# A change to a kernel

A Trainium2 kernel in raw Bass. Each change is traced through the code before it is run; then its result is given, and at the end why.

## The inputs

From the reference program:

~~~python
D_MODEL = 1024
BATCH = 1
SEQ = 1024
DEPTH = 2
MIX_WIDTH = D_MODEL
A_WIDTH = MIX_WIDTH // 2
B_WIDTH = MIX_WIDTH - A_WIDTH
A_HEADS = 4
A_V_HEAD = A_WIDTH // A_HEADS
A_QK_HEAD = A_V_HEAD // 2
B_HEAD = 64
B_Q_HEADS = B_WIDTH // B_HEAD
B_KV_HEADS = 2
B_REP = B_Q_HEADS // B_KV_HEADS
GRID_W = 64
ROPE_THETA = 10000.0
NUM_BUCKETS = 32
MAX_DISTANCE = 128
Q_BLOCK = 128
EPS = 1e-6
SPLIT_SIZES = [A_WIDTH, A_WIDTH, A_WIDTH, A_WIDTH,
               B_WIDTH, B_KV_HEADS * B_HEAD, B_KV_HEADS * B_HEAD, B_WIDTH]
IN_COLS = sum(SPLIT_SIZES)
SPLIT_POINTS = [int(v) for v in np.cumsum(SPLIT_SIZES)[:-1]]
D_MIX = D_MODEL
A_WIDTH_2 = D_MIX // 2
A_GROUPS = 8
A_GDIM = A_WIDTH_2 // A_GROUPS
CHUNK = 128
B_HEADS = 8
HEAD_DIM = (D_MIX - A_WIDTH_2) // B_HEADS
B_WIDTH_2 = B_HEADS * HEAD_DIM
IDX_HEADS = 8
IDX_DIM = HEAD_DIM
TOPK_MAX = 256
LN_EPS = 1e-5
ALPHA = (2.0 * DEPTH) ** 0.25
BETA = (8.0 * DEPTH) ** -0.25
D_IN = sum(SPLITS)
_drawn_inputs = setup_inputs
def setup_inputs(seed=0):
    out = dict(first_inputs(seed))
    for name, value in second_inputs(seed + 1).items():
        if name != "x":
            out[name + "_2"] = value
    return out
def setup_inputs(seed=0):
    import zlib
    import numpy as np
    out = dict(_drawn_inputs(seed))
    spreads = {}
    factors = {'q_norm_g': 8.0,
     'k_norm_g': 8.0,
     'v_norm_g_2': 31.692,
     'v_norm_b_2': 29.407,
     'b_spatial_2': 8.0}
    for name, (base, spread) in spreads.items():
        noise = np.random.default_rng([zlib.crc32(name.encode()), seed]).standard_normal(out[name].shape)
        drawn = base * np.exp(spread * noise) if base else spread * noise
        out[name] = __import__('jax').numpy.asarray(drawn.astype(out[name].dtype))
    for name, factor in factors.items():
        out[name] = (out[name] * factor).astype(out[name].dtype)
    return out
~~~

## The kernel

This version passes the check below. Parts that the changes do not touch are left out, as marked.

~~~python
import math
from contextlib import ExitStack
import numpy as np
import concourse.bass as bass
from concourse import mybir
ALU = mybir.AluOpType
ACT = mybir.ActivationFunctionType
F32 = mybir.dt.float32
F32R = mybir.dt.float32r
I32 = mybir.dt.int32
BF16 = mybir.dt.bfloat16
I16 = mybir.dt.int16
U16 = mybir.dt.uint16
AX = mybir.AxisListType.X
P = 128
BANK = 512
D = 1024
S = 1024
T = S // P
K = D // P
HALF = S // BANK
DEPTH = 2
HD = 64
A_HEADS = 4
# ... lines 25 to 33 left out
EARLY = 2
_named = {}
def unique(name):
    _named[name] = _named.get(name, 0) + 1
    return name if _named[name] == 1 else f"{name}_{_named[name]}"
class Phase:
    stale = []
    def __init__(self, nc, joins=None, continued=False):
        self.nc, self.joins, self.continued = nc, joins, continued
        self.ctx = joins.ctx if joins else ExitStack()
        self.sems = joins.sems if joins else []
# ... lines 45 to 68 left out
class Seam:
    def __init__(self, ph, pv_done, products, o_read, y_done, pairs, mixed, gates, scored, scores, turned, turns, read_last):
        self.ph, self.pv_done, self.products, self.o_read = ph, pv_done, products, o_read
# ... lines 72 to 82 stand in the diff
class IndexSeam:
    def __init__(self, ph, hi_done, lo_done, turned, stacks, sc_done, units, relued, summed, rows, cut):
        self.ph, self.hi_done, self.lo_done, self.turned, self.stacks = ph, hi_done, lo_done, turned, stacks
        self.sc_done, self.units, self.relued, self.summed, self.rows, self.cut = sc_done, units, relued, summed, rows, cut
# ... lines 87 to 96 left out
    def __init__(self, eng, sem):
        self.eng, self.sem, self.n = eng, sem, 0
# ... lines 99 to 103 left out
    rows = S // HD
# ... lines 105 to 110 left out
    ss = np.stack([-s, s], axis=-1).reshape(S, HD)
# ... lines 112 to 129 left out
def build(nc, a, out):
    with ExitStack() as ctx:
        def sb(name, shape, dt=F32, c=ctx):
            return c.enter_context(nc.sbuf_tensor(unique(name), shape, dt))
        ps = ctx.enter_context(nc.psum_tensor("ps", [P, 8, BANK], F32))
        ident = sb("ident", [P, P])
        ones_mean = sb("ones_mean", [P, P])
        nhalf = sb("nhalf", [P, 1])
        env = dict(ps=ps, ident=ident, ones_mean=ones_mean, nhalf=nhalf, sb=sb,
                   xcur=nc.dram_tensor("xcur", [S, D], F32, kind="Internal").ap(),
                   bias_rows=nc.dram_tensor("bias_rows", [A_HEADS, 2 * S], F32, kind="Internal"),
                   bias_tiles=nc.dram_tensor("bias_tiles", [A_HEADS * P, 2 * S - P], F32, kind="Internal").ap(),
                   gates=nc.dram_tensor("gates", [2, 8, P, BANK], F32, kind="Internal").ap(),
# ... lines 143 to 149 left out
        first = ctx.enter_context(ExitStack())
        env["cos_sin"] = sb("cos_sin_t", [P, T, 2, HD], c=first)
        hs = ExitStack()
        hh, hl = both_halves(nc, hs)
        early = early_chunks(nc, a, hs, "w_in", 0, 2048)
# ... lines 155 to 163 left out
def opening_phase(nc, a, env, x_from, gain_cols, hh, hl, early):
# ... lines 165 to 171 left out
    Q = T // 2
    with ExitStack() as c:
        def sb(name, shape, dt=F32):
            return c.enter_context(nc.sbuf_tensor(unique(name), shape, dt))
        onehot = sb("onehot", [NUM_BUCKETS, 2 * S])
        relb = sb("relb", [NUM_BUCKETS, A_HEADS])
        rows = sb("rows", [A_HEADS, 2 * S])
# ... lines 179 to 194 left out
        ss = sb("n_ss", [P, T])
        var = sb("n_var", [P, T])
        rstd = sb("n_rstd", [P, T])
        ps, ident, nhalf = env["ps"], env["ident"], env["nhalf"]
# ... lines 199 to 342 left out
                step(nc.vector.tensor_tensor(env["neg_lam"][:, :], dots[:, :, 1], dots[:, :, 0], ALU.subtract))
# ... lines 344 to 348 left out
class Early:
    def __init__(self, nc, tile, weights, both):
        self.weights, self.tile, self.both, self.begun = weights, tile, both, ()
        self.hi, self.lo = both[:, 0, :, :], both[:, 1, :, :]
        self.more = []
        self.slots = [(tile[:, i, :], nc.alloc_semaphore(unique("early_in"))) for i in range(EARLY)]
# ... lines 355 to 369 left out
    def arrived(self, eng, ch, w_in, size):
        if ch < EARLY:
            eng.wait_ge(self.slots[ch][1], 16)
        elif ch < self.loaded():
# ... lines 374 to 388 stand in the diff
    items = [(bq, 8, 0), (bkv, 2, 1)]
    units = [(t, j) for t in range(T) for j in range(2)]
    def opens(g):
        return K * (g + 1) + R - 1
    SQUARES, POWER = opens(BKV), opens(BKV) + 4
    turns_at = {ch: t for t, ch in enumerate([28, 29, 30, 31, 32, 33, 34, 36])}
# ... lines 395 to 400 stand in the diff
        th = sb("p_tanh", [P, 2, BANK])
        ada_w = sb("ada_w", [P, 2, BANK])
        ada_acc = sb("ada_acc", [P, 2, BANK])
        tabs = sb("r_tabs", [P, T, 2, 2, HD])
# ... lines 405 to 432 stand in the diff
                    g, k = divmod(ch, K)
                    if ch >= R + SPLIT:
                        sp.wait_ge(lo_done, ch - R + 1 - SPLIT)
                    c0, n = columns[g]
                    if ch >= early.loaded():
                        sp.dma_start(raw(ch)[:, 0:n], a["w_in"][l, k * P:(k + 1) * P, c0:c0 + n]).then_inc(w_in[ch % R], 16)
                    for i, gate in enumerate(gates):
                        if ch == opens(gate) + R:
                            for b in range(8):
                                sp.wait_ge(dve_emptied, dve_base[gate] + b + 1)
                                sp.dma_start(env["gates"][i, b], into[gate][:, b, :]).then_inc(gate_out, 16)
                if l == 0:
                    src = env["bias_rows"].ap()
                    shifted = bass.AP(tensor=src.tensor, offset=P - 1, ap=[[2 * S, A_HEADS], [-1, P], [1, 2 * S - P]])
                    sp.dma_start(env["bias_tiles"].rearrange("(h p) m -> h p m", p=P),
                                 shifted).then_inc(env["bias_ready"], 16)
                sp.wait_ge(gate_out, 16 * 16)
            @ph.block.scalar
            def _(act):
                def split(ch):
                    n = columns[ch // K][1]
                    early.arrived(act, ch, w_in, R)
                    if ch >= R:
# ... lines 456 to 462 stand in the diff
                        if g in gates:
                            u = tanh_base[g] + b
                            act.wait_ge(bank_done, early.made(8 * g + 7, b))
                            if u >= 2:
# ... lines 467 to 475 stand in the diff
                        act.wait_ge(ada_used, u - 1)
# ... lines 477 to 507 left out
            def _(dve):
                step = Steps(dve, own)
                def split(ch):
                    n = columns[ch // K][1]
                    dve.wait_ge(hi_done, ch + 1 - SPLIT)
                    if ch >= R:
                        dve.wait_ge(bank_done, early.made(ch - R, 7))
# ... lines 515 to 521 stand in the diff
                        if g in gates:
                            u = tanh_base[g] + b
# ... lines 524 to 532 stand in the diff
                    dve.wait_ge(ada_in[u % 2], 16 * (u // 2 + 1))
# ... lines 534 to 541 left out
                def tables(j):
                    gain = qk_gain[:, j, :]
# ... lines 544 to 601 left out
            def _(pe):
                for ch in range(C):
# ... lines 604 to 608 left out
                    for b in range(8):
                        if ch < EARLY and b in early.begun:
                            continue
# ... lines 612 to 618 stand in the diff
                            terms = [(w_h[:, f], hh[:, k, tok]), (w_h[:, f], hl[:, k, tok]), (w_l[:, f], hh[:, k, tok])]
                        else:
                            tok = slice(b * P, (b + 1) * P)
                            s_h, s_l = hh[:, k, tok], hl[:, k, tok]
                            o = ps[:, b, 0:n]
                            terms = [(s_h, w_h[:, 0:n]), (s_h, w_l[:, 0:n]), (s_l, w_h[:, 0:n])]
                        for i, (lhs, rhs) in enumerate(terms):
                            mm = nc.tensor.matmul(o, lhs, rhs, start=(k == 0 and i == 0), stop=(k == K - 1 and i == 2))
                        mm.then_inc(bank_done, 1)
def heads_phase(nc, env, tag, groups, queries, group_of, y_of, bias=None, load=(), ahead=(), gating=(), host=None):
    causal = bias is not None
    ps, ident = env["ps"], env["ident"]
    QB, RING, SLOTS, NS = 4, 16, 4, 4
    NP = len(group_of)
    NB, NSB, NG = 2 * T * NP, 4 * NP, len(groups)
    TURN, READ = 8, 13
    def query_tile(g):
        at = g % (2 * T) // 2
# ... lines 637 to 639 left out
    def half_of(n):
        return 1 - n // 2 % 2 if causal else n // 2 % 2
# ... lines 642 to 650 left out
        return sum(keys(g) for g in range(slot))
# ... lines 652 to 662 left out
    START, END = -5, NB + 14
    plan = {g: [] for g in range(START, END + 1)}
    for z, (_, at) in enumerate(stacks):
# ... lines 666 to 671 left out
    order = [e for g in range(START, END + 1) for e in plan[g]]
    number = {e: i for i, e in enumerate(order)}
    rank = {e: i for i, e in enumerate([e for e in order if e[0] == "attn"])}
    moved = {e: i + 1 for i, e in enumerate([e for e in order if e[0] == "stack"])}
    last_tile = [number["attn", n, tiles(n) - 1] + 1 for n in range(NSB)]
    last_rank = [rank["attn", n, tiles(n) - 1] + 1 for n in range(NSB)]
    stack_of = {what: z for z, (what, _) in enumerate(stacks)}
    with ExitStack() as c:
        def sb(name, shape, dt=F32):
            return c.enter_context(nc.sbuf_tensor(unique(tag + name), shape, dt))
# ... lines 682 to 691 stand in the diff
            vv = [at_host("values", [P, T, P], o, F32R) for o in values_at]
            stg = [at_host("stage", [P, T, 2 * HD], o) for o in stage_at]
            pr = [at_host("prob", [P, S], o)[:, :] for o in row_at]
            o_hi, o_lo = [at_host(name, [P, BANK], biases + o * S) for name, o in (("o_hi", 12), ("o_lo", 14))]
            ath, atl = host.ath, host.atl
            small = host.small
            zero, nm, sums, rr = small[:, 0:1], small[:, 8:8 + NS], small[:, 16:16 + NS], small[:, 24:24 + NS]
        else:
            key_st = [sb("key_stack", [P, 2, S], F32R) for _ in range(NG)]
            query_st = [sb("query_stack", [P, 2, S], F32R) for _ in range(2)]
            vv = [sb("values", [P, T, P], F32R) for _ in range(NG)]
            ath = sb("attn_t_hi", [P, SLOTS, BANK], F32R)
            atl = sb("attn_t_lo", [P, SLOTS, BANK], F32R)
            o_hi, o_lo = sb("o_hi", [P, BANK]), sb("o_lo", [P, BANK])
# ... lines 706 to 712 left out
        steps = host.steps if host else [lambda eng: iter(())] * 4
        alone = host.alone if host else 0
# ... lines 715 to 717 left out
        def scale_of(z):
            return 1.0 if stacks[z][0][0] == "k" else HD ** -0.5
        def bank(e):
            return 4 + number[e] % (2 if host and number[e] < 4 else 3)
# ... lines 722 to 732 left out
        with Phase(nc, joins=host.ph if host else None, continued=True) as ph:
# ... lines 734 to 757 left out
            def _(act):
                def take(e):
                    act.wait_ge(turned, number[e] + 1)
                    if e[0] == "stack":
# ... lines 762 to 769 left out
                        nc.scalar.activation(stack(z)[:, 0, side * BANK:(side + 1) * BANK], ps[:, bank(e), :], ACT.Copy,
                                             scale=scale_of(z)).then_inc(stk_hi, 1)
                        return
                    kk, lo = rank[e], tile_lo(e[1], e[2])
                    if kk >= SLOTS:
                        act.wait_ge(pv_done, kk - SLOTS + 1)
                    elif host:
                        act.wait_ge(host.pv_done, host.products)
                    nc.scalar.activation(ath[:, kk % SLOTS, lo:], ps[:, bank(e), lo:], ACT.Copy).then_inc(th_done, 1)
                def exponent(g):
                    act.wait_ge(shifted, g + 1)
                    if g >= NS:
                        act.wait_ge(recip, g - NS + 1)
                    nc.scalar.activation(prob(g), prob(g), ACT.Exp, bias=nm[:, g % NS:g % NS + 1], scale=-1.0,
# ... lines 784 to 790 stand in the diff
                                         groups[i][0].unsqueeze(2).broadcast_to([P, T, 2, HD]), ACT.Copy).then_inc(staged, 1)
                before = steps[0](act)
                for _ in range(alone):
                    next(before)
                for g in range(START, END + 1):
# ... lines 796 to 907 left out
            def _(pe):
# ... lines 909 to 976 left out
                before = steps[3](pe)
                for _ in range(2 * alone):
                    next(before)
                for g in range(START, END + 1):
                    next(before, None)
                    next(before, None)
                    for e in plan.get(g - 2, []):
                        product(e)
                    if g % 2 and 0 <= g + 1 < NB:
                        scores(g + 1)
                    for e in plan[g]:
# ... lines 988 to 1009 stand in the diff
        return rank["attn", n, T - 1] + 1
    def due(g, delay):
        n, i = divmod(g - delay, QB)
        return n if i == 0 and 0 <= n < NSB else None
    with ExitStack() as c:
# ... lines 1015 to 1023 stand in the diff
        atl = sb("attn_t_lo", [P, SLOTS, BANK], F32R)
        guest_small = sb("guest_small", [P, 32])
# ... lines 1026 to 1029 left out
        sq4 = sb("o_sums_sq", [P, QB])
        var4 = sb("o_var", [P, QB])
# ... lines 1032 to 1045 stand in the diff
            bias_in, gate_in = ph.sems_of("a_bias_in", 2), ph.sems_of("a_gate_in", A_HEADS)
            def bank(e):
                return 4 + number[e] % 2
            def score_bank(g):
                return 4 if g < 6 and g % 2 else 0
            def scores_of(g, m):
                b = score_bank(g) + 2 * m
                return ps[:, b:b + 2, :].rearrange("p b n -> p (b n)")
            def row0(g):
# ... lines 1055 to 1062 stand in the diff
                    if h >= 2:
                        sp.wait_ge(shifted, 2 * T * (h - 1))
# ... lines 1065 to 1072 stand in the diff
                    what(i)
                for n in range(4, NSB):
                    gate(n)
# ... lines 1076 to 1088 stand in the diff
                    nc.scalar.activation(ath[:, kk % SLOTS, :], ps[:, bank(e), :], ACT.Copy).then_inc(th_done, 1)
                def read_out(n):
                    act.wait_ge(pv_done, multiplied_all(n))
                    if n >= 2:
                        act.wait_ge(y_done, n - 1)
                    nc.scalar.activation(osb[:, n % 2, :], ps[:, 6, :], ACT.Copy, scale=gain).then_inc(o_read, 1)
                    if n >= 1:
                        act.wait_ge(mean_done, n)
                    nc.scalar.activation(osq[:, :], ps[:, 6, :], ACT.Square).then_inc(o_read, 1)
                def exponents(g):
                    for m, row, out in ((0, row0(g), s0[:, g % NS0:g % NS0 + 1]),
# ... lines 1100 to 1103 left out
                        if m == 1 and g >= NS:
                            act.wait_ge(inverted, g - NS + 1)
                        nc.scalar.activation(row, row, ACT.Exp, bias=nm[:, g % NS, m:m + 1], scale=-1.0,
                                             accum_out=out).then_inc(exped, 1)
                for g in range(START, END + 1):
                    for e in plan.get(g - 1, []):
                        take(e)
                    if due(g, 11) is not None:
                        read_out(due(g, 11))
# ... lines 1113 to 1133 stand in the diff
                                            ath[:, kk % SLOTS, :].bitcast(F32), ALU.subtract).then_inc(tl_done, 1)
                def shift(g):
                    h, qb = divmod(g, T)
                    if qb == 0:
                        dve.wait_ge(bias_in[h % 2], 16 * (h // 2 + 1))
                    dve.wait_ge(scored, g + 1)
                    bias = bias_t[:, h % 2, (T - 1 - qb) * P:(T - 1 - qb) * P + S]
                    if g >= NS:
                        dve.wait_ge(exped, 2 * (g - NS + 1))
# ... lines 1143 to 1174 left out
                for g in range(START, END + 3):
# ... lines 1176 to 1181 left out
                    if due(g, 15) is not None:
                        scale_out(due(g, 15))
# ... lines 1184 to 1193 stand in the diff
                    pool.wait_ge(ratio_done, g + 1)
                    nc.gpsimd.tensor_scalar(row1(g), row1(g), ratio[:, g % NS:g % NS + 1], 1.0, ALU.mult,
                                            ALU.mult).then_inc(scaled, 1)
                    pool.wait_ge(scaled, g + 1)
                    nc.gpsimd.tensor_tensor(row0(g), row0(g), row1(g), ALU.add).then_inc(combined, 1)
                def root(n):
# ... lines 1200 to 1205 left out
                    for i in range(QB):
                        ins = nc.gpsimd.tensor_scalar(dg[:, i * P:(i + 1) * P], ident[:, :], var4[:, i:i + 1], 1.0,
# ... lines 1208 to 1219 stand in the diff
                    if due(g, 13) is not None:
                        root(due(g, 13))
                    if due(g, 15) is not None:
                        gate(due(g, 15))
                    yield
# ... lines 1225 to 1273 stand in the diff
                    for e in range(HALF):
                        k_cols = slice(e * BANK, (e + 1) * BANK)
# ... lines 1276 to 1283 stand in the diff
                    if n >= 1:
                        pe.wait_ge(o_scaled, n)
                    for i in range(QB):
                        mm = nc.tensor.matmul(ps[:, 7, i:i + 1], osq[:, i * P:(i + 1) * P], env["ones_mean"][:, 0:1],
                                              start=True, stop=True)
                    mm.then_inc(mean_done, 1)
# ... lines 1290 to 1293 left out
                for g in range(START, END + 3):
# ... lines 1295 to 1302 left out
                    yield
                    for e in plan.get(g, []):
# ... lines 1305 to 1311 stand in the diff
    ps, ident = env["ps"], env["ident"]
    rms = post[0] == "rms"
# ... lines 1314 to 1318 left out
    xt, yt, nt = late[0:4], late[4:6], late[6:8]
    with ExitStack() as c:
        def sb(name, shape, dt=F32):
            return c.enter_context(nc.sbuf_tensor(unique(name), shape, dt))
        wh = sb("o_w_hi", [P, K, D], F32R)
        wl = sb("o_w_lo", [P, K, D], F32R)
        ss = sb("o_ss", [P, 2, T])
        st = sb("o_st", [P, 2, 2, 2, 6])
        mv = sb("o_mv", [P, 2, T, 2])
        rstd = sb("o_rstd", [P, 2, T])
# ... lines 1329 to 1343 left out
            first_hi, first_lo = ph.sem("first_hi"), ph.sem("first_lo")
# ... lines 1345 to 1675 left out
def both_halves(nc, c):
    hh = c.enter_context(nc.sbuf_tensor(unique("hh"), [P, K, S], F32R, side="right"))
    hl = c.enter_context(nc.sbuf_tensor(unique("hl"), [P, K, S], F32R, side="right"))
# ... lines 1679 to 1683 left out
def opening_rows(nc, c, w_out):
    tile = c.enter_context(nc.sbuf_tensor(unique("o_raw"), [P, 2, D], F32, side="right"))
    return [(tile[:, i, :], w_out(i), nc.alloc_semaphore(unique("opened"))) for i in range(2)]
def first_layer(nc, a, env, l, hs, hh, hl, early, x_from, x_to):
    following = ExitStack()
# ... lines 1689 to 1705 stand in the diff
        rs = ExitStack()
        opening = opening_rows(nc, rs, w_out)
        seam = heads_phase(nc, env, "b_", [(bkv[:, :, i * HD:(i + 1) * HD], bkv[:, :, P + i * HD:P + (i + 1) * HD])
                                    for i in range(2)],
                    lambda p: bq[:, :, p * P:(p + 1) * P], [0, 0, 1, 1],
# ... lines 1711 to 1714 left out
        qs.close()
        if l == DEPTH - 1:
            scale, shift, centred = env["mod_cols"][:, 0, 1, :], env["mod_cols"][:, 0, 0, :], True
        else:
            scale, shift, centred = env["g_cols"][:, l + 1, :], None, False
# ... lines 1720 to 1726 stand in the diff
                      opened=[(tile, sem) for tile, _, sem in opening], early=early,
                      mod=0 if l == DEPTH - 1 else None, seam=seam)
    return following, hh, hl, early
def index_project_phase(nc, a, env, l, hh, hl, q_idx, kv, k_wide, v, v_mean, v_var, early):
    ps = env["ps"]
    R = 4
    Q_IDX, V, KEYS = range(3)
    columns = [[(2688, 512)], [(512, 512)], [(2048, 2 * HD), (3144, 2 * HD)]]
    width = [sum(n for _, n in parts) for parts in columns]
    into = {Q_IDX: [q_idx], V: [v], KEYS: [kv, k_wide]}
# ... lines 1737 to 1742 left out
    with ExitStack() as c:
        def sb(name, shape, dt=F32):
            return c.enter_context(nc.sbuf_tensor(unique(name), shape, dt))
# ... lines 1746 to 1873 left out
    ps, rope2 = env["ps"], env["rope2"]
    R = 3
    Q, GATE_B, GATE_A, U = range(4)
    columns = [1536, 2176, 1024, 0]
# ... lines 1878 to 1892 left out
        def sb(name, shape, dt=F32):
            return c.enter_context(nc.sbuf_tensor(unique(name), shape, dt))
# ... lines 1895 to 1898 left out
        kept = sb("select_kept", [P, 4])
# ... lines 1900 to 2198 left out
    ps, ident = env["ps"], env["ident"]
# ... lines 2200 to 2203 left out
        def sb(name, shape, dt=F32):
            return c.enter_context(nc.sbuf_tensor(unique(name), shape, dt))
# ... lines 2206 to 2211 left out
        rows = [(qb, 2 * p + m) for qb, p in units for m in range(2)]
        def stack(z, e):
            return k_st[:, e, :] if z == 0 else q_st[:, 2 * (z - 1) + e, :]
        def scale_of(z):
            return HD ** -0.5 if z else 1.0
# ... lines 2217 to 2314 left out
        def sb(name, shape, dt=F32, c=outer):
            return c.enter_context(nc.sbuf_tensor(unique(name), shape, dt))
# ... lines 2317 to 2358 left out
        hh, hl = both_halves(nc, following)
        early = None if last else early_chunks(nc, a, following, "w_in_2", l + 1, 2688)
        spare = sb("closing_rows", [P, 7, D])
        cols = env["mod_cols"][:, min(l + 1, DEPTH - 1), :, :]
# ... lines 2363 to 2401 left out
~~~

## The check

Each version is built for the chip and then run in the instruction-level simulator with its race detector on. The run must end, and the outputs must be finite and agree with the reference within bounds. A version can fail by a data race, a semaphore race, a deadlock, NaN or inf, wrong values, a read of memory that it has not written, or a refusal by the build. The simulator fills memory that was never written with NaN and refuses most reads of bytes that still belong to an earlier tile. The race detector takes semaphore waits and drains, with what follows from them, as order. Queue order serves between TensorE's matmuls and transposes, except in the row-tile case below; on another engine it does not order a compute instruction's write after an earlier compute instruction's read, whatever the distance. It also counts as data races, when nothing orders them, two engines on one PSUM bank and 32-partition quadrant, reads included; two matmuls from different row tiles of one tiling mode into one bank and quadrant; and two Pool instructions in which different Q7 cores both read or both write the same 16 partitions, the cores being counted from each operand's start partition. A wait on an engine's compute instruction covers its earlier compute instructions. Most reads of SBUF or PSUM bytes last written under another tensor's name are refused, padding included.

## Change 1, to the kernel above

~~~diff
--- before.py
+++ after.py
@@ -72,11 +72,11 @@
         self.scored, self.scores, self.turned, self.turns, self.read_last = scored, scores, turned, turns, read_last
         self.y_done, self.pairs, self.mixed, self.gates = y_done, pairs, mixed, gates
 class Host:
-    def __init__(self, ph, steps, alone, at, av_at, ath, atl, small, guest_lo, v_lo, scored, shifted, combined, turned,
+    def __init__(self, ph, steps, alone, at, av_at, ath, atl, small, guest_lo, two_heads, scored, shifted, combined, turned,
                  tl_done, pv_done, o_read, o_scaled, y_done, turns, products, rows, blocks, guest_rank):
         self.ph, self.steps, self.alone = ph, steps, alone
         self.at, self.av_at, self.ath, self.atl, self.small = at, av_at, ath, atl, small
-        self.guest_lo, self.v_lo, self.scored, self.shifted, self.combined = guest_lo, v_lo, scored, shifted, combined
+        self.guest_lo, self.two_heads, self.scored, self.shifted, self.combined = guest_lo, two_heads, scored, shifted, combined
         self.turned, self.tl_done, self.pv_done, self.o_read = turned, tl_done, pv_done, o_read
         self.o_scaled, self.y_done = o_scaled, y_done
         self.turns, self.products, self.rows, self.blocks, self.guest_rank = turns, products, rows, blocks, guest_rank
@@ -374,15 +374,15 @@
             eng.wait_ge(self.more[ch - EARLY][1], 16)
         else:
             eng.wait_ge(w_in[ch % size], 16 * (ch // size + (0 if ch % size < self.loaded() else 1)))
-def first_project_phase(nc, a, env, l, hh, hl, bq, bkv, aq, ak, av, cos_sin, qk_gain, early):
+def first_project_phase(nc, a, env, l, hh, hl, bq, bkv, aq, ak, rows_lo, v_lo, cos_sin, qk_gain, early):
     ps = env["ps"]
     R = 4
     BQ, BKV, GATE_A, GATE_B, AV, AQ, AK = range(7)
     columns = [(2048, 512), (2560, 256), (1536, 512), (2816, 512), (1024, 512), (0, 512), (512, 512)]
     G = len(columns)
     C = G * K
-    into = {BQ: bq, BKV: bkv, GATE_A: ak, GATE_B: aq, AV: av, AQ: aq, AK: ak}
-    gates = (GATE_A, GATE_B)
+    into = {BQ: bq, BKV: bkv, GATE_A: ak, GATE_B: aq, AQ: aq, AK: ak}
+    gates, heads_across = (GATE_A, GATE_B), (AQ, AK)
     NH = B_HEADS + 2
     ADA = [(g, k) for g in range(3 * D // BANK) for k in range(K)]
     ADA_FROM = 4
@@ -395,6 +395,7 @@
     with ExitStack() as c:
         def sb(name, shape, dt=F32):
             return c.enter_context(nc.sbuf_tensor(unique(name), shape, dt))
+        at = -(-nc.sbuf_base // 32) * 32
         raw = early.ring(sb("w_raw", [P, R - EARLY, BANK]), R)
         wh, wl = early.halves(sb("w_hi", [P, R - EARLY, BANK], F32R), sb("w_lo", [P, R - EARLY, BANK], F32R), R)
         SPLIT = early.split()
@@ -405,28 +406,42 @@
         sq = sb("r_sq", [P, 2, BANK])
         t1 = sb("r_t1", [P, BANK])
         t2 = sb("r_t2", [P, BANK])
+        first_hi = sb("first_hi", [P, 2, S], F32R)
         ss = sb("r_ss", [P, T, NH])
-        rstd = sb("r_rstd", [P, T, NH])
-        def kept(g, b):
-            return b + 1 if g in gates else b // 2 + 1
+        rstd = ss
+        v_hi = nc.alloc_sbuf_tensor_at(unique("values_hi"), [P, A_HEADS, T, P], F32R, offset=at + 24 * S)
+        def halved(g, b):
+            return g == AV or g in heads_across and b < HALF
+        def by_act(g, b):
+            return halved(g, b) or g not in gates and b % 2 == 0
+        def by_dve(g, b):
+            return halved(g, b) or g in gates or b % 2 == 1
         act_base, dve_base, tanh_base = {}, {}, {}
         na = nd = nt = 0
         for g in range(G):
             act_base[g], dve_base[g], tanh_base[g] = na, nd, nt
-            if g in gates:
-                nd, nt = nd + 8, nt + 8
-            else:
-                na, nd = na + 4, nd + 4
+            na, nd = na + sum(by_act(g, b) for b in range(8)), nd + sum(by_dve(g, b) for b in range(8))
+            nt += 8 if g in gates else 0
         with Phase(nc) as ph:
             w_in, ada_in = ph.sems_of("w_in", R), ph.sems_of("ada_in", 2)
             (hi_done, lo_done, bank_done, act_emptied, dve_emptied, tanh_done, gate_out, ada_used, ada_out, squared,
              summed, powed, own) = [ph.sem(n) for n in (
                  "hi_done", "lo_done", "bank_done", "act_emptied", "dve_emptied", "tanh_done", "gate_out", "ada_used",
                  "ada_out", "squared", "summed", "powed", "own")]
+            def act_count(g, b):
+                return act_base[g] + sum(by_act(g, i) for i in range(b + 1))
+            def dve_count(g, b):
+                return dve_base[g] + sum(by_dve(g, i) for i in range(b + 1))
             def emptied_at(g, b):
-                if g in gates or b % 2:
-                    return dve_emptied, dve_base[g] + (b + 1 if g in gates else b // 2 + 1)
-                return act_emptied, act_base[g] + b // 2 + 1
+                return (dve_emptied, dve_count(g, b)) if by_dve(g, b) else (act_emptied, act_count(g, b))
+            def scale_of(g):
+                return HD ** -0.5 if g == AQ else 1.0
+            def bank_of(g, b):
+                return ps[:, b, :].rearrange("p (h c) -> p h c", c=P) if g == AV else ps[:, b, 0:columns[g][1]]
+            def upper_half(g, b):
+                return v_hi[:, :, b, :] if g == AV else first_hi[:, g - AQ, b * BANK:(b + 1) * BANK]
+            def lower_half(g, b):
+                return v_lo[:, :, b, :] if g == AV else rows_lo[g - AQ][:, b, :]
             @ph.sync
             def _(sp):
                 for ch in range(C):
@@ -456,7 +471,6 @@
                         act.wait_ge(bank_done, early.made(ch - R, 7))
                     nc.scalar.activation(wh(ch)[:, 0:n], raw(ch)[:, 0:n], ACT.Copy).then_inc(hi_done, 1)
                 def empty(g):
-                    n = columns[g][1]
                     if g == AQ:
                         act.wait_ge(gate_out, 16 * 16)
                     for b in range(8):
@@ -467,9 +481,10 @@
                                 before = gates[0] if u - 2 < 8 else gates[1]
                                 act.wait_ge(dve_emptied, dve_base[before] + (u - 2) % 8 + 1)
                             nc.scalar.activation(th[:, u % 2, :], ps[:, b, :], ACT.Tanh, scale=0.5).then_inc(tanh_done, 1)
-                        elif b % 2 == 0:
+                        elif by_act(g, b):
                             act.wait_ge(bank_done, early.made(8 * g + 7, b))
-                            nc.scalar.activation(into[g][:, b, :], ps[:, b, 0:n], ACT.Copy).then_inc(act_emptied, 1)
+                            nc.scalar.activation(upper_half(g, b) if halved(g, b) else into[g][:, b, :], bank_of(g, b),
+                                                 ACT.Copy, scale=scale_of(g)).then_inc(act_emptied, 1)
                 def fetch(u):
                     g, k = ADA[u]
                     if u >= 2:
@@ -515,7 +530,6 @@
                     nc.vector.tensor_tensor(wl(ch)[:, 0:n], raw(ch)[:, 0:n], wh(ch)[:, 0:n].bitcast(F32),
                                             ALU.subtract).then_inc(lo_done, 1)
                 def empty(g):
-                    n = columns[g][1]
                     if g == AQ:
                         dve.wait_ge(gate_out, 16 * 16)
                     for b in range(8):
@@ -524,9 +538,18 @@
                             dve.wait_ge(tanh_done, u + 1)
                             nc.vector.scalar_tensor_tensor(into[g][:, b, :], th[:, u % 2, :], 1.0, ps[:, b, :], ALU.add,
                                                            ALU.mult).then_inc(dve_emptied, 1)
-                        elif b % 2:
+                        elif halved(g, b):
+                            dve.wait_ge(act_emptied, act_count(g, b))
+                            nc.vector.scalar_tensor_tensor(lower_half(g, b), bank_of(g, b), scale_of(g),
+                                                           upper_half(g, b).bitcast(F32), ALU.mult,
+                                                           ALU.subtract).then_inc(dve_emptied, 1)
+                        elif by_dve(g, b):
                             dve.wait_ge(bank_done, early.made(8 * g + 7, b))
-                            nc.vector.tensor_copy(into[g][:, b, :], ps[:, b, 0:n]).then_inc(dve_emptied, 1)
+                            if g == AQ:
+                                ins = nc.vector.tensor_scalar(into[g][:, b, :], bank_of(g, b), scale_of(g), None, ALU.mult)
+                            else:
+                                ins = nc.vector.tensor_copy(into[g][:, b, :], bank_of(g, b))
+                            ins.then_inc(dve_emptied, 1)
                 def weigh(u):
                     g, k = ADA[u]
                     acc, by = ada_acc[:, g % 2, :], env["cond"][:, k:k + 1]
@@ -612,7 +635,7 @@
                         if k == 0 and g >= 1:
                             sem, value = emptied_at(g - 1, b)
                             pe.wait_ge(sem, value)
-                        if g in gates:
+                        if g in gates or g in heads_across:
                             f = slice((b // 2) * P, (b // 2 + 1) * P)
                             tok = slice((b % 2) * BANK, (b % 2 + 1) * BANK)
                             o = ps[:, b, :]
@@ -682,10 +705,10 @@
         def at_host(name, shape, offset, dt=F32):
             return nc.alloc_sbuf_tensor_at(unique(tag + name), shape, dt, offset=offset)
         if host:
-            nat, slots, biases, rows = host.at, host.at + 16 * S, host.at + 32 * S, host.at + 48 * S
-            keys_at, queries_at = (host.av_at + 4 * S, slots), (biases, slots + 8 * S)
-            values_at, stage_at = (host.av_at + 12 * S, rows), (host.av_at, rows + 4 * S)
-            row_at = ([nat + 4 * S * i for i in range(4)] + [biases + 8 * S] + [rows + 4 * S * (10 + i) for i in range(3)]
+            odd_hi, biases, v_hi, even_hi, rows = [host.at + o * S for o in (0, 8, 24, 40, 48)]
+            keys_at, queries_at = (host.av_at, host.av_at + 8 * S), (biases, v_hi + 8 * S)
+            values_at, stage_at = (v_hi + 4 * S, rows), (v_hi, rows + 4 * S)
+            row_at = ([odd_hi, odd_hi + 4 * S, even_hi, even_hi + 4 * S] + [biases + 8 * S] + [rows + 4 * S * (10 + i) for i in range(3)]
                       + [rows + 4 * S * (2 + i) for i in range(8)])
             key_st = [at_host("key_stack", [P, 2, S], o, F32R) for o in keys_at]
             query_st = [at_host("query_stack", [P, 2, S], o, F32R) for o in queries_at]
@@ -784,7 +807,7 @@
                                          accum_out=sums[:, g % NS:g % NS + 1]).then_inc(exped, 1)
                 def stage(i):
                     if host and i == 0:
-                        act.wait_ge(host.v_lo, A_HEADS)
+                        act.wait_ge(host.pv_done, host.two_heads)
                     elif host:
                         act.wait_ge(host.turned, host.turns)
                     nc.scalar.activation(stg[i][:, :, :].rearrange("p t (two d) -> p t two d", two=2),
@@ -988,22 +1011,20 @@
                         turn(e)
         return Seam(ph, pv_done, len(rank), o_read, y_done, NP, mixed, len(gating), scored, NB // 2, turned, len(order),
                     lambda act: close(act, NSB - 1))
-def diff_phase(nc, env, aq, ak, av, av_at, gate_tiles, neg_lam, gain, first):
+def diff_phase(nc, env, aq, ak, rows_of_lo, v_lo, av_at, gate_tiles, neg_lam, gain, first):
     ps, ident = env["ps"], env["ident"]
     QB, ROWS0, ROWS1, SLOTS, NS, NS0 = 4, 10, 3, 4, 4, 16
     NB, NSB = T * A_HEADS, 2 * A_HEADS
-    START, END = -2, NB + 13
+    START, END = 0, NB + 13
     GUEST = NB - 4
+    Q_HI, K_HI, Q_LO, K_LO = 2, 4, 4, 6
     plan = {g: [] for g in range(START, END + 1)}
-    for h in range(A_HEADS):
-        plan[T * h - 1 if h else START] += [("nat", h, w, e) for w in range(2) for e in range(HALF)]
     for n in range(NSB):
         for j in range(T):
             plan[QB * n + 6 + j // 2].append(("attn", n, j))
     order = [e for g in range(START, END + 1) for e in plan[g]]
     number = {e: i for i, e in enumerate(order)}
-    rank = {e: i for i, e in enumerate([e for e in order if e[0] == "attn"])}
-    part = {e: i for i, e in enumerate([e for e in order if e[0] == "nat"])}
+    rank = number
     def turned_all(n):
         return number["attn", n, T - 1] + 1
     def multiplied_all(n):
@@ -1015,9 +1036,10 @@
         def sb(name, shape, dt=F32):
             return c.enter_context(nc.sbuf_tensor(unique("a_" + name), shape, dt))
         at = -(-nc.sbuf_base // 32) * 32
-        nat = sb("rows", [P, 2, 2, S], F32R)
-        vv = sb("values", [P, 2, 2, T, P], F32R)
+        odd_hi = sb("odd_hi", [P, 2, S], F32R)
         bias_t = sb("bias", [P, 2, 2 * S])
+        v_hi = sb("values_hi", [P, A_HEADS, T, P], F32R)
+        even_hi = sb("even_hi", [P, 2, S], F32R)
         p0 = sb("prob0", [P, ROWS0, S])
         p1 = sb("prob1", [P, ROWS1, S])
         ath = sb("attn_t_hi", [P, SLOTS, BANK], F32R)
@@ -1032,14 +1054,19 @@
         osb = sb("o_gained", [P, 2, BANK])
         osq = sb("o_sq", [P, BANK])
         dg = sb("o_diag", [P, BANK])
-        def gate_at(n):
-            h, half = divmod(n, 2)
-            return ak[:, QB * half:QB * (half + 1), h * P:(h + 1) * P]
+        def row_hi(h, w):
+            return (odd_hi if h % 2 else even_hi)[:, w, :]
+        def row_of(h, w):
+            return (ak if w else aq)[:, HALF * h:HALF * (h + 1), :].rearrange("p e n -> p (e n)")
+        def row_lo(h, w):
+            return rows_of_lo[w][:, HALF * h:HALF * (h + 1), :].rearrange("p e n -> p (e n)")
+        def half_of(h, w, low):
+            return row_lo(h, w) if low else row_hi(h, w)
         with Phase(nc, continued=True) as ph:
-            (nat_hi, nat_lo, v_hi, v_lo, turned, scored, shifted, exped, inverted, ratio_done, scaled, combined,
+            (rows_hi, rows_lo, turned, scored, shifted, exped, inverted, ratio_done, scaled, combined,
              th_done, tl_done, pv_done, o_read, mean_done, sq4_done, var_done, pow_done, diag_done, spread, o_scaled,
              y_done) = [ph.sem("a_" + n) for n in (
-                 "nat_hi", "nat_lo", "v_hi", "v_lo", "turned", "scored", "shifted", "exped", "inverted", "ratio_done",
+                 "rows_hi", "rows_lo", "turned", "scored", "shifted", "exped", "inverted", "ratio_done",
                  "scaled", "combined", "th_done", "tl_done", "pv_done", "o_read", "mean_done", "sq4_done", "var_done",
                  "pow_done", "diag_done", "spread", "o_scaled", "y_done")]
             guest_lo = ph.sem("b_stk_lo")
@@ -1055,8 +1082,6 @@
                 return p0[:, g % ROWS0, :]
             def row1(g):
                 return p1[:, g % ROWS1, :]
-            def scale_of(w):
-                return 1.0 if w else HD ** -0.5
             @ph.sync
             def _(sp):
                 def bias(h):
@@ -1065,8 +1090,8 @@
                     sp.dma_start(bias_t[:, h % 2, 0:2 * S - P],
                                  env["bias_tiles"][h * P:(h + 1) * P, :]).then_inc(bias_in[h % 2], 16)
                 def gate(n):
-                    sp.wait_ge(turned, number["nat", n // 2, 1, HALF - 1] + 1)
-                    sp.dma_start(gate_at(n), gate_tiles[n].rearrange("p (t c) -> p t c", c=P)).then_inc(gate_in[n // 2], 16)
+                    sp.wait_ge(scored, T * (n // 2 + 1))
+                    sp.dma_start(ak[:, n, :], gate_tiles[n]).then_inc(gate_in[n // 2], 16)
                 if first:
                     sp.wait_ge(env["bias_ready"], 16)
                 for what, i in ((bias, 0), (bias, 1), (gate, 0), (gate, 1), (bias, 2), (gate, 2), (gate, 3), (bias, 3)):
@@ -1076,13 +1101,6 @@
             def scalar_steps(act):
                 def take(e):
                     act.wait_ge(turned, number[e] + 1)
-                    if e[0] == "nat":
-                        _, h, w, half = e
-                        if h >= 1:
-                            act.wait_ge(scored, T * h)
-                        nc.scalar.activation(nat[:, w, 0, half * BANK:(half + 1) * BANK], ps[:, bank(e), :], ACT.Copy,
-                                             scale=scale_of(w)).then_inc(nat_hi, 1)
-                        return
                     kk = rank[e]
                     if kk >= SLOTS:
                         act.wait_ge(pv_done, kk - SLOTS + 1)
@@ -1113,21 +1131,14 @@
                     if 1 <= g <= NB:
                         exponents(g - 1)
                     h, i = divmod(g, T)
-                    if i == 1 and 0 <= h < A_HEADS:
-                        if h >= 2:
-                            act.wait_ge(pv_done, multiplied_all(2 * (h - 2) + 1))
-                        nc.scalar.activation(vv[:, h % 2, 0, :, :], av[:, :, h * P:(h + 1) * P], ACT.Copy).then_inc(v_hi, 1)
+                    if i in (Q_HI, K_HI) and h + 1 < A_HEADS:
+                        w = int(i == K_HI)
+                        if h >= 1:
+                            act.wait_ge(scored, T * h)
+                        nc.scalar.activation(row_hi(h + 1, w), row_of(h + 1, w), ACT.Copy).then_inc(rows_hi, 1)
                     yield
             def vector_steps(dve):
                 def take(e):
-                    if e[0] == "nat":
-                        _, h, w, half = e
-                        cols = slice(half * BANK, (half + 1) * BANK)
-                        dve.wait_ge(nat_hi, part[e] + 1)
-                        nc.vector.scalar_tensor_tensor(nat[:, w, 1, cols], ps[:, bank(e), :], scale_of(w),
-                                                       nat[:, w, 0, cols].bitcast(F32), ALU.mult,
-                                                       ALU.subtract).then_inc(nat_lo, 1)
-                        return
                     kk = rank[e]
                     dve.wait_ge(th_done, kk + 1)
                     nc.vector.tensor_tensor(atl[:, kk % SLOTS, :], ps[:, bank(e), :],
@@ -1184,10 +1195,11 @@
                     if 0 <= g < NB:
                         shift(g)
                     h, i = divmod(g, T)
-                    if i == 2 and 0 <= h < A_HEADS:
-                        dve.wait_ge(v_hi, h + 1)
-                        nc.vector.tensor_tensor(vv[:, h % 2, 1, :, :], av[:, :, h * P:(h + 1) * P],
-                                                vv[:, h % 2, 0, :, :].bitcast(F32), ALU.subtract).then_inc(v_lo, 1)
+                    if i in (Q_LO, K_LO) and h + 1 < A_HEADS:
+                        w = int(i == K_LO)
+                        dve.wait_ge(rows_hi, 2 * h + w + 1)
+                        nc.vector.tensor_tensor(row_lo(h + 1, w), row_of(h + 1, w), row_hi(h + 1, w).bitcast(F32),
+                                                ALU.subtract).then_inc(rows_lo, 1)
                     yield
             def gpsimd_steps(pool):
                 def combine(g):
@@ -1208,12 +1220,9 @@
                                                       ALU.mult, ALU.mult)
                     ins.then_inc(diag_done, 1)
                 def gate(n):
-                    h, s = divmod(n, 2)
                     pool.wait_ge(o_scaled, n + 1)
-                    pool.wait_ge(gate_in[h], 32)
-                    y = aq[:, QB * s:QB * (s + 1), h * P:(h + 1) * P]
-                    nc.gpsimd.tensor_tensor(y, osb[:, n % 2, :].rearrange("p (t c) -> p t c", c=P),
-                                            gate_at(n), ALU.mult).then_inc(y_done, 1)
+                    pool.wait_ge(gate_in[n // 2], 32)
+                    nc.gpsimd.tensor_tensor(aq[:, n, :], osb[:, n % 2, :], ak[:, n, :], ALU.mult).then_inc(y_done, 1)
                 for g in range(START, END + 3):
                     if 2 <= g < NB + 2:
                         combine(g - 2)
@@ -1225,49 +1234,35 @@
             def tensor_steps(pe):
                 def turn(e):
                     i = number[e]
-                    since = e[0] == "attn" and QB * e[1] + 6 + e[2] // 2 - GUEST
-                    if e == ("attn", 0, 0):
+                    _, n, j = e
+                    since = QB * n + 6 + j // 2 - GUEST
+                    if i == 0:
                         pe.wait_ge(shifted, 12)
-                    if e[0] == "attn" and 1 <= since <= 2:
+                    if 1 <= since <= 2:
                         pe.wait_ge(guest_lo, 2 * since - 1 + i % 2)
                     elif i >= 2:
-                        before = order[i - 2]
-                        if before[0] == "nat":
-                            pe.wait_ge(nat_lo, part[before] + 1)
-                        else:
-                            pe.wait_ge(tl_done, rank[before] + 1)
-                    if e[0] == "nat":
-                        _, h, w, half = e
-                        for i in range(QB):
-                            mm = nc.tensor.transpose(ps[:, bank(e), i * P:(i + 1) * P],
-                                                     (ak if w else aq)[:, QB * half + i, h * P:(h + 1) * P], ident[:, :])
-                    else:
-                        _, n, j = e
-                        if j == 0:
-                            pe.wait_ge(combined, QB * (n + 1))
-                        for i in range(QB):
-                            mm = nc.tensor.transpose(ps[:, bank(e), i * P:(i + 1) * P],
-                                                     p0[:, (QB * n + i) % ROWS0, j * P:(j + 1) * P], ident[:, :])
+                        pe.wait_ge(tl_done, i - 1)
+                    if j == 0:
+                        pe.wait_ge(combined, QB * (n + 1))
+                    for i in range(QB):
+                        mm = nc.tensor.transpose(ps[:, bank(e), i * P:(i + 1) * P],
+                                                 p0[:, (QB * n + i) % ROWS0, j * P:(j + 1) * P], ident[:, :])
                     mm.then_inc(turned, 1)
                 def product(e):
-                    if e[0] == "nat":
-                        return
                     _, n, j = e
                     kk, h = rank[e], n // 2
                     pe.wait_ge(tl_done, kk + 1)
-                    if n % 2 == 0 and j == 0:
-                        pe.wait_ge(v_lo, h + 1)
                     if j == 0 and n >= 1:
                         pe.wait_ge(o_read, 2 * n)
-                    v_h, v_l = vv[:, h % 2, 0, j, :], vv[:, h % 2, 1, j, :]
+                    v_h, v_l = v_hi[:, h, j, :], v_lo[:, h, j, :]
                     p_h, p_l = ath[:, kk % SLOTS, :], atl[:, kk % SLOTS, :]
                     nc.tensor.matmul(ps[:, 6, :], v_h, p_h, start=(j == 0), stop=False)
                     nc.tensor.matmul(ps[:, 6, :], v_h, p_l, start=False, stop=False)
                     nc.tensor.matmul(ps[:, 6, :], v_l, p_h, start=False, stop=(j == T - 1)).then_inc(pv_done, 1)
                 def scores(g):
                     h, qb = divmod(g, T)
-                    if qb == 0:
-                        pe.wait_ge(nat_lo, 4 * (h + 1))
+                    if qb == 0 and h >= 1:
+                        pe.wait_ge(rows_lo, 2 * h)
                     if g >= 2:
                         pe.wait_ge(shifted, 2 * g if g > 6 else 2 * (g - 1))
                     q_cols = slice(qb * P, (qb + 1) * P)
@@ -1276,8 +1271,8 @@
                         for i, (q, k) in enumerate([(0, 0), (0, 1), (1, 0)]):
                             for m in range(2):
                                 rows = slice(m * HD, (m + 1) * HD)
-                                mm = nc.tensor.matmul(ps[:, score_bank(g) + 2 * m + e, :], nat[rows, 0, q, q_cols],
-                                                      nat[rows, 1, k, k_cols], start=(i == 0), stop=(i == 2))
+                                mm = nc.tensor.matmul(ps[:, score_bank(g) + 2 * m + e, :], half_of(h, 0, q)[rows, q_cols],
+                                                      half_of(h, 1, k)[rows, k_cols], start=(i == 0), stop=(i == 2))
                     mm.then_inc(scored, 1)
                 def mean(n):
                     pe.wait_ge(o_read, 2 * n + 2)
@@ -1305,7 +1300,7 @@
                         turn(e)
                     yield
         return Host(ph, (scalar_steps, vector_steps, gpsimd_steps, tensor_steps), GUEST - START, at, av_at, ath, atl,
-                    guest_small, guest_lo, v_lo, scored, shifted, combined, turned, tl_done, pv_done, o_read, o_scaled,
+                    guest_small, guest_lo, multiplied_all(3), scored, shifted, combined, turned, tl_done, pv_done, o_read, o_scaled,
                     y_done, len(order), len(rank), NB, NSB,
                     rank["attn", (GUEST - 6) // QB, (GUEST - 6) % QB * 2])
 def closing_phase(nc, a, env, source, w_out, x_from, x_to, hh, hl, late, free, post, following, opened, early, mod, seam):
@@ -1689,17 +1684,21 @@
     with ExitStack() as outer:
         def sb(name, shape, dt=F32, c=outer):
             return c.enter_context(nc.sbuf_tensor(unique(name), shape, dt))
+        aq_at = -(-nc.sbuf_base // 32) * 32
         aq = sb("aq", [P, T, 512])
         bq = sb("bq", [P, T, 512])
         bkv = sb("bkv", [P, T, 256])
+        ak_at = -(-nc.sbuf_base // 32) * 32
         ak = sb("ak", [P, T, 512])
+        rows_lo = [nc.alloc_sbuf_tensor_at(unique(name), [P, T, 512], F32R, offset=at)
+                   for name, at in (("queries_lo", aq_at), ("keys_lo", ak_at))]
         y_b = ak[:, :, :].rearrange("p (n two) c -> p n (two c)", two=2)
         qs = ExitStack()
         av_at = -(-nc.sbuf_base // 32) * 32
-        av = sb("av", [P, T, 512], c=qs)
-        first_project_phase(nc, a, env, l, hh, hl, bq, bkv, aq, ak, av, env["cos_sin"], env["qk_gain"][:, l], early)
+        v_lo = sb("values_lo", [P, A_HEADS, T, P], F32R, c=qs)
+        first_project_phase(nc, a, env, l, hh, hl, bq, bkv, aq, ak, rows_lo, v_lo, env["cos_sin"], env["qk_gain"][:, l], early)
         hs.close()
-        host = diff_phase(nc, env, aq, ak, av, av_at, [env["gates"][0, n] for n in range(2 * A_HEADS)],
+        host = diff_phase(nc, env, aq, ak, rows_lo, v_lo, av_at, [env["gates"][0, n] for n in range(2 * A_HEADS)],
                           env["neg_lam"][:, l:l + 1], env["g_sub"][:, l:l + 1], l == 0)
         def w_out(k):
             return a["w_out"][l, k * P:(k + 1) * P, :]
@@ -1720,7 +1719,7 @@
         hh, hl = both_halves(nc, following)
         early = early_chunks(nc, a, following, *(("w_in", l + 1, 2048) if l < DEPTH - 1 else ("w_in_2", 0, 2688)))
         closing_phase(nc, a, env,
-                      lambda k: aq[:, :, k * P:(k + 1) * P] if k < 4 else y_b[:, k - 4, :].rearrange("p (t c) -> p t c", c=P),
+                      lambda k: aq[:, 2 * k:2 * k + 2, :].rearrange("p n (t c) -> p (n t) c", c=P) if k < 4 else y_b[:, k - 4, :].rearrange("p (t c) -> p t c", c=P),
                       w_out, x_from, x_to, hh, hl,
                       late=rows_of_1024(aq, ak), free=rows_of_1024(bq, bkv),
                       post=("rms", row(a["post_norm_g"][l])), following=(scale, shift, centred),
~~~

### Trace

1. The diff in order.
- Host: `v_lo` becomes `two_heads`, a count on `pv_done`.
- first_project_phase: takes `rows_lo, v_lo`. It adds `at`, `first_hi` [P,2,S] (8 KiB) and `v_hi` at `at + 24 * S` (16 KiB). `rstd = ss`. Emptying counts come from `by_act`/`by_dve`. AV goes to `v_hi`/`v_lo`, and AQ and AK come out transposed.
- PE: `heads_across` uses the gates' operand order.
- heads_phase host offsets: stacks, values, stage and rows move. `stage(0)` waits on `pv_done`.
- diff_phase: the "nat" turns go. `odd_hi`, `v_hi`, `even_hi`, `rows_hi` and `rows_lo` come in, and START is 0. Gate tiles land in `ak[:, n, :]`, y in `aq[:, n, :]`.
- first_layer: `rows_lo` aliases aq and ak, `v_lo` replaces av, and the closing source view changes.

2. Emptying counts. BQ and BKV: act 4, DVE 4 each. Gates: act 0, DVE 8. AV: 8 and 8. AQ and AK: banks 0 and 1 go to both engines, then 2, 4, 6 to act and 3, 5, 7 to DVE, so act 5 and DVE 5. For AQ, `act_count(AQ, 1)` is act_base + 2, which act reaches after bank 1. DVE waits on it, then reads the same bank after act, so the two readers do not meet on a bank. `emptied_at` returns the DVE count for halved banks, and DVE's increment follows act's. For bank 4 it returns act_base + 4 (banks 0, 1, 2, 4). The counts hold.

3. Does `v_hi` at at+24K..at+40K overwrite live scratch? Before it come w_raw, w_hi, w_lo, p_tanh, ada_w and ada_acc, 4 KiB each: 24 KiB. `tabs` is 8*2*2*64*4 = 8 KiB, then `sq` 4 KiB, t1 and t2 2 KiB each: 40 KiB with nothing else between. So `v_hi` covers tabs, sq, t1 and t2. The AV empty waits `bank_done` of chunk 39. PE needs DVE's `lo_done` for that chunk, and the turns sit at chunks 28 to 36 of DVE's schedule. A wait on an engine's compute instruction covers its earlier compute instructions, so the DVE turns are ordered before act's write, as far as the printed lines show. The rest of that loop is left out.

4. Transposed projection. `f` selects head b//2 and `tok` half b%2, so bank b holds head b//2's 128 features on partitions for 512 tokens. `row_of(h, w)` takes `[:, 2h:2h+2, :]`, 1024 tokens in order. The HD**-0.5 scale is applied to AQ in each of the three emptying forms, and row_hi of later heads copies it unscaled. The values agree with the old `scale_of(w)`.

5. Rows of later heads. At h=0, i=2, act writes odd_hi for head 1. DVE waits `rows_hi` 2h+w+1 = 1, then subtracts into `row_lo(1,0)`, the same bytes as `row_of(1,0)`: in place at equal addresses and element size. `scores(8)` waits `rows_lo` 2, and head 3 waits 6. For head 2, act waits `scored` 8 before overwriting even_hi, and head 0's scores are the readers. These are ordered.

6. Gates and y. `gate(0)` waits `scored` 8, so head 0's key lows are read before the DMA into `ak[:, 0, :]`; n=7 waits 32. Pool waits `gate_in` 32, then writes `aq[:, n, :]`, where that head's queries are dead by the same wait. Reads of ak and aq are under the names that the DMA and Pool wrote. In the closing view, k takes n=2k, 2k+1 with t in 4, giving eight token tiles. That holds.

7. Guest placement. `stage(0)` writes `v_hi` 0..4K, head 0's values, after `two_heads` = multiplied_all(3), which finishes heads 0 and 1. `vv[0]` lies at `v_hi + 4K`, head 1's. `key_st[0]` lies on v_lo heads 0 and 1. The guest uses start at GUEST = 28, and with START 0 `alone` is 28, matching the first yields. No stray trip appears.

8. Names: who writes the new diff_phase tiles before their first read? `row_hi(0, w)` is `even_hi`, and diff_phase writes it only for `h + 1` even, that is head 2 at h=1. So scores(0) to scores(7) read `even_hi[rows, q_cols]` with no write in diff_phase. The bytes come from `first_hi` in the project phase: offset 40 KiB there, and odd_hi 8 + bias 16 + values_hi 16 = 40 KiB here. The addresses coincide.

9. Does the coincidence suffice? The writing tensor is `sb("first_hi", ...)` inside first_project_phase's own context, closed at its end. The reading tensor is `sb("even_hi", ...)`, which diff_phase names "a_even_hi". The check refuses most reads of bytes last written under another tensor's name. `rows_lo` and `v_lo` are passed as the same tensor objects through the arguments. `first_hi` is not, and the printed call returns nothing. No later write under "a_even_hi" precedes the first `scores`.

10. The same for values. `v_hi` is written under `unique("values_hi")` by `alloc_sbuf_tensor_at` and read in `product` as `sb("values_hi")`, named "a_values_hi". No instruction in diff_phase writes it now, since the old `nc.scalar.activation(vv[...])` was removed. All four heads' high values are therefore read under a name that never wrote them.

11. Weighing. Counts, scales, waits and guest offsets close on the printed lines. The carry-over of high halves by equal address under two names does not: the first score matmuls of diff_phase would meet it on every schedule, with the value products behind. The remaining doubt is whether the left-out phase code makes such a handover acceptable. The forecast is a refused read at the first scores.

Verdict before the run: it reads memory that it has not written, or goes out of bounds (chance of passing: 27 in 100).

### Result

The version read memory that it had not written, or went out of bounds.

~~~text
RuntimeError: Attempt to read data for sbuf tensor a_even_hi (id: 68) accessed memory that's potentially conflicting with
  - first_hi (line 397, 
~~~

## Trying a fix

Steps 8 to 10 found this fault: the message refuses a read through `a_even_hi` (id 68) over bytes written as `first_hi`; it is cut after line 397, the return of the project phase's `sb`. Both `first_hi` and `values_hi` need their writing tensor handed on.

~~~diff
--- before.py
+++ after.py
@@ -407,8 +407,9 @@
         t1 = sb("r_t1", [P, BANK])
         t2 = sb("r_t2", [P, BANK])
-        first_hi = sb("first_hi", [P, 2, S], F32R)
+        sb("first_hi_space", [P, 2, S], F32R)
         ss = sb("r_ss", [P, T, NH])
         rstd = ss
         v_hi = nc.alloc_sbuf_tensor_at(unique("values_hi"), [P, A_HEADS, T, P], F32R, offset=at + 24 * S)
+        first_hi = nc.alloc_sbuf_tensor_at(unique("first_hi"), [P, 2, S], F32R, offset=at + 40 * S)
         def halved(g, b):
             return g == AV or g in heads_across and b < HALF
@@ -649,4 +650,5 @@
                             mm = nc.tensor.matmul(o, lhs, rhs, start=(k == 0 and i == 0), stop=(k == K - 1 and i == 2))
                         mm.then_inc(bank_done, 1)
+    return first_hi, v_hi
 def heads_phase(nc, env, tag, groups, queries, group_of, y_of, bias=None, load=(), ahead=(), gating=(), host=None):
     causal = bias is not None
@@ -1012,5 +1014,5 @@
         return Seam(ph, pv_done, len(rank), o_read, y_done, NP, mixed, len(gating), scored, NB // 2, turned, len(order),
                     lambda act: close(act, NSB - 1))
-def diff_phase(nc, env, aq, ak, rows_of_lo, v_lo, av_at, gate_tiles, neg_lam, gain, first):
+def diff_phase(nc, env, aq, ak, rows_of_lo, even_hi, v_hi, v_lo, av_at, gate_tiles, neg_lam, gain, first):
     ps, ident = env["ps"], env["ident"]
     QB, ROWS0, ROWS1, SLOTS, NS, NS0 = 4, 10, 3, 4, 4, 16
@@ -1039,6 +1041,6 @@
         odd_hi = sb("odd_hi", [P, 2, S], F32R)
         bias_t = sb("bias", [P, 2, 2 * S])
-        v_hi = sb("values_hi", [P, A_HEADS, T, P], F32R)
-        even_hi = sb("even_hi", [P, 2, S], F32R)
+        sb("values_hi", [P, A_HEADS, T, P], F32R)
+        sb("even_hi", [P, 2, S], F32R)
         p0 = sb("prob0", [P, ROWS0, S])
         p1 = sb("prob1", [P, ROWS1, S])
@@ -1697,7 +1699,8 @@
         av_at = -(-nc.sbuf_base // 32) * 32
         v_lo = sb("values_lo", [P, A_HEADS, T, P], F32R, c=qs)
-        first_project_phase(nc, a, env, l, hh, hl, bq, bkv, aq, ak, rows_lo, v_lo, env["cos_sin"], env["qk_gain"][:, l], early)
+        first_hi, v_hi = first_project_phase(nc, a, env, l, hh, hl, bq, bkv, aq, ak, rows_lo, v_lo, env["cos_sin"],
+                                             env["qk_gain"][:, l], early)
         hs.close()
-        host = diff_phase(nc, env, aq, ak, rows_lo, v_lo, av_at, [env["gates"][0, n] for n in range(2 * A_HEADS)],
+        host = diff_phase(nc, env, aq, ak, rows_lo, first_hi, v_hi, v_lo, av_at, [env["gates"][0, n] for n in range(2 * A_HEADS)],
                           env["neg_lam"][:, l:l + 1], env["g_sub"][:, l:l + 1], l == 0)
         def w_out(k):
~~~

The score and value products now read through the tensors that wrote the bytes, and head 2's queries and keys use the same tensor as head 0's. The unnamed `sb` calls keep 8 and 16 KiB reserved, so no space total moves. The new risk is small: equal bases in both phases. A larger one is a second fault in the guest's placement, such as `key_st[1]` over the low values of heads 2 and 3, whose waits are left out. Passing is somewhat likelier than not. Chance of passing: 62 in 100.

The patched version failed with a data race.

~~~text
RaceCondition: Single-core race (core 0)
WRITE(o_w_lo) without proper synchronization with prior op READ(b_o_hi_3090) which is Pool instruction #220, but this WRITE is only synchronized with Pool instructions through #219.
Prior Instruction I-6020 :  PL TensorTensor wait:S[b_normed]>=64 out=[dt.float32@b_o_lo_3091_set+32768:[[512, 64], [1, 512]]] in=[dt.float32@b_o_lo_3091_set+32768:[[512, 64], [1, 512]], dt.float32@b_o_hi_3090_set+32768:[[512, 64], [1, 512]]] op=AluOpType.add  update:S[b_o_sum]++1
Current Instruction I-8881 : DVE TensorTensor wait:S[w_hi_2]>=2 out=[dt.float32r@o_w_lo_set+1024:[[8192, 128], [1, 1024]]] in=[dt.float32@o_raw_set+1024:[[2048, 128], [1, 1024]], dt.float32@o_w_hi_set+1024:[[8192, 128], [1, 1024]]] op=AluOpType.subtract  update:S[w_lo_2]++1
~~~

### A second try, on top of the first

The first fault is gone: the phase handover now runs, and a fault that it hid shows. The DVE write of `o_w_lo` at element 1024, chunk 1, is ordered only after Pool #219, while Pool #220 reads `b_o_hi`. Closing's weights likely start at `av_at`, so chunk 1 of `wl` spans 36 to 40 KiB. `host.at` is `av_at` plus 16 KiB; change 1 moved `biases` from 32 to 8 KiB past it, so `o_hi` and `o_lo`, at `biases` plus 12 and 14 KiB, fall on exactly those bytes. Before, they lay under chunk 7. The opened chunks 0 and 1 are split before the last output sum. The repair must put `o_hi` and `o_lo` back under chunk 7, at `even_hi + 4 * S`. The probability row there takes their place.

~~~diff
--- before.py
+++ after.py
@@ -711,5 +711,5 @@
             keys_at, queries_at = (host.av_at, host.av_at + 8 * S), (biases, v_hi + 8 * S)
             values_at, stage_at = (v_hi + 4 * S, rows), (v_hi, rows + 4 * S)
-            row_at = ([odd_hi, odd_hi + 4 * S, even_hi, even_hi + 4 * S] + [biases + 8 * S] + [rows + 4 * S * (10 + i) for i in range(3)]
+            row_at = ([odd_hi, odd_hi + 4 * S, even_hi, biases + 12 * S] + [biases + 8 * S] + [rows + 4 * S * (10 + i) for i in range(3)]
                       + [rows + 4 * S * (2 + i) for i in range(8)])
             key_st = [at_host("key_stack", [P, 2, S], o, F32R) for o in keys_at]
@@ -718,5 +718,5 @@
             stg = [at_host("stage", [P, T, 2 * HD], o) for o in stage_at]
             pr = [at_host("prob", [P, S], o)[:, :] for o in row_at]
-            o_hi, o_lo = [at_host(name, [P, BANK], biases + o * S) for name, o in (("o_hi", 12), ("o_lo", 14))]
+            o_hi, o_lo = [at_host(name, [P, BANK], even_hi + o * S) for name, o in (("o_hi", 4), ("o_lo", 6))]
             ath, atl = host.ath, host.atl
             small = host.small
~~~

The outputs return to `host.at` plus 44 KiB, the place they held before change 1. Row 3 now lies on bias slot 1; guest scores of blocks 2 and 3 follow the host turn that waits `combined` 32, hence the last bias read. Its last guest user is likely block 51, and chunk 0 already overwrote row 4's bytes without a report. Space is unchanged. Left-out waits for the other moved tiles, `key_st[1]` above all, remain the risk, but a pass is likelier. Chance of passing: 70 in 100.

The patched version passed the check.

The run confirms both repairs together, in the simulator only, not on a chip. The last patch cures the race by moving storage, with no wait added and no overlap given up; no hunk was run alone. "The repair must put" is too strong: any place free that late would do. "are split before the last output sum" guesses at left-out lines; the message shows only missing order. The closing base, block 51 and chunk 0's silence are inferences too. So is the order of row 3's first guest use after the last bias read, since the lines that give each block its row are left out.

## Why change 1 failed

Two rules decide the case. The check refuses most reads of bytes last written under another tensor's name. Before the change diff_phase wrote `nat` and `vv` itself, under the names that it read. By the code's arithmetic the bytes would be the intended ones on a chip, so there only the checker objects.

The second rule, the check's too, is that a write over bytes an earlier instruction reads on another engine needs waits or drains that order it after that read. The old host layout kept the guest's outputs under the last chunk of the closing weights, which the earlier version passed with. Moving `biases` while keeping offsets 12 and 14 took that distance away. This fault is one of order: a chip could overwrite the outputs before Pool reads them.

The trace in hindsight. The forecast was right, and by the real cause. Steps 8 and 9 decided it: equal addresses do not carry a tensor's name along.

Step 10's second handover was not reached in the first run. The patched version lacks it, since one `v_hi` object serves both phases. The result settles step 11's doubt: the phase code does not excuse the handover.

The trace fell short at the guest placement. Step 7 followed `stage(0)`, `vv[0]` and `key_st[0]`, but not `o_hi` and `o_lo`, nor what the closing phase later lays on the guest's bytes. Step 11 then counted the guest offsets as closed. The second run showed that they were not.

Step 3 rested on left-out lines for the PE's `lo_done` wait and the order of DVE's turns, and said so in part.

To carry over. When a change hands data from one phase to the next by placing two allocations at the same address, check, where reads are judged by tensor name as here, that the reader uses the tensor under which the bytes were last written, not only that the offsets match. When it moves a base address, recount every tile placed from that base, against the phase that follows as well.
